# A change to a kernel

A Trainium2 kernel in Tile. Each change is traced through the code before it is run; then its result is given, and at the end why.

## The inputs

From the reference program:

~~~python
D_MODEL = 2048
BATCH = 1
SEQ = 512
DEPTH = 1
NUM_MIXERS = 2
EPS = 1e-6
ATT_HEAD_DIM = 64
ATT_Q_HEADS = D_MODEL // ATT_HEAD_DIM
ATT_KV_HEADS = ATT_Q_HEADS // 8
ATT_GROUP = ATT_Q_HEADS // ATT_KV_HEADS
WINDOW = 128
ATT_BLOCK = WINDOW
ROPE_THETA = 10000.0
QKV_WIDTH = (ATT_Q_HEADS + 2 * ATT_KV_HEADS) * ATT_HEAD_DIM
SSM_D_INNER = 2 * D_MODEL
SSM_HEAD_DIM = 64
SSM_HEADS = SSM_D_INNER // SSM_HEAD_DIM
SSM_GROUPS = 8
SSM_HEADS_PER_GROUP = SSM_HEADS // SSM_GROUPS
SSM_STATE = 128
SSM_CONV = 4
SSM_CHUNK = 256
SSM_CONV_DIM = SSM_D_INNER + 2 * SSM_GROUPS * SSM_STATE
SSM_IN_WIDTH = SSM_D_INNER + SSM_CONV_DIM + SSM_HEADS
SSM_NORM_GROUP = SSM_D_INNER // SSM_GROUPS
D_FF = -(-(8 * D_MODEL) // (3 * 256)) * 256
N_ATTN_LAYERS = (DEPTH + NUM_MIXERS - 1) // NUM_MIXERS
N_SSM_LAYERS = DEPTH // NUM_MIXERS
kernel_name = 'hybrid_swa_sink_mamba2_swiglu'
~~~

The reference program's inputs, by name, type and shape:

~~~text
x: float32 [1, 512, 2048]
positions: int32 [1, 512]
mixer_norm: float32 [1, 2048]
ffn_norm: float32 [1, 2048]
attn_w_qkv: float32 [1, 2048, 2560]
attn_q_norm: float32 [1, 64]
attn_k_norm: float32 [1, 64]
attn_sinks: float32 [1, 32]
attn_w_o: float32 [1, 2048, 2048]
ssm_w_in: float32 [0, 2048, 10304]
ssm_conv_w: float32 [0, 4, 6144]
ssm_conv_b: float32 [0, 6144]
ssm_dt_bias: float32 [0, 64]
ssm_a_log: float32 [0, 64]
ssm_d: float32 [0, 64]
ssm_norm: float32 [0, 4096]
ssm_w_out: float32 [0, 4096, 2048]
ffn_w_gate: float32 [1, 2048, 5632]
ffn_w_up: float32 [1, 2048, 5632]
ffn_w_down: float32 [1, 5632, 2048]
~~~

## The kernel

This version passes the check below. Lines that stand in the diff are not repeated here, as marked.

~~~python
from contextlib import ExitStack
import numpy as np
import concourse.bass as bass
import concourse.tile as tile
from concourse import mybir
from concourse.masks import make_identity
from concourse._compat import with_exitstack
F32 = mybir.dt.float32
F32R = mybir.dt.float32r
I32 = mybir.dt.int32
U8 = mybir.dt.uint8
AF = mybir.ActivationFunctionType
ALU = mybir.AluOpType
AX = mybir.AxisListType
PSUM = bass.MemoryType.PSUM
P = 128
S = 512
D = 2048
NT = S // P
KT = D // P
HD = 64
NKV = 4
GRP = 8
DFF = 5632
EPS = 1e-6
NEG = -3.0e38
TWO_PI = 2.0 * np.pi
def _two_pi_parts():
    parts, rest = [], float(TWO_PI)
    for _ in range(3):
        m, e = np.frexp(rest)
        part = float(np.ldexp(np.floor(m * 256.0), int(e) - 8))
        parts.append(part)
        rest -= part
    parts.append(float(np.float32(rest)))
    return parts
@with_exitstack
def hybrid_layer(ctx, tc, x, positions, inv_freq, mixer_norm, ffn_norm, w_qkv, q_norm, k_norm, sinks,
                 w_o, w_gate, w_up, w_down, out):
    nc = tc.nc
    act, dve, pool, pe = nc.scalar, nc.vector, nc.gpsimd, nc.tensor
    def sb_pool(name, bufs=1, **kw):
        return ctx.enter_context(tc.tile_pool(name=name, bufs=bufs, **kw))
    cp = sb_pool("consts")
    wp = sb_pool("weights")
    hp = sb_pool("acts")
    accA = ctx.enter_context(tc.tile_pool(name="accA", bufs=4, space=PSUM))
    def copy_r(dst, src, scale=None):
        if scale is None:
            act.activation(dst, src, AF.Copy)
        else:
            act.activation(dst, src, AF.Copy, scale=scale)
    def sub(dst, a, b):
        dve.tensor_tensor(dst, a, b, ALU.subtract)
    def rsqrt(dst, src, tmp):
        dve.tensor_scalar(tmp.bitcast(I32), src.bitcast(I32), 1, None, ALU.logical_shift_right)
        dve.tensor_scalar(dst.bitcast(I32), tmp.bitcast(I32), -1.0, float(0x5F3759DF), ALU.mult, ALU.add)
        for _ in range(4):
            dve.tensor_tensor(tmp, dst, dst, ALU.mult)
            dve.scalar_tensor_tensor(tmp, tmp, -0.5, src, ALU.mult, ALU.mult)
            dve.scalar_tensor_tensor(dst, tmp, 1.5, dst, ALU.add, ALU.mult)
    NRAW, NSPL = 3, 3
    wlist = []
# ... lines 64 to 122 stand in the diff
    dve.tensor_copy(identr, ident)
    gains = cp.tile([P, 36], F32, name="gains")
    sink_b = cp.tile([P, 32], F32, name="sink_b")
    nsink = cp.tile([P, 32], F32, name="nsink")
    rstd = cp.tile([P, NT], F32, name="rstd")
    rs2 = cp.tile([P, NT], F32, name="rs2")
    rs8 = cp.tile([P, NT], F32, name="rs8")
    mask = cp.tile([P, P], U8, name="mask")
    negc = cp.tile([P, 1], F32, name="negc")
    halfpi = cp.tile([P, 1], F32, name="halfpi")
    attx = ExitStack()
    ap_ = attx.enter_context(tc.tile_pool(name="att", bufs=1, side="right", reuse_waits="tile"))
    psc = attx.enter_context(tc.tile_pool(name="psc", bufs=1, space=PSUM, side="right", reuse_waits="tile"))
    pst = attx.enter_context(tc.tile_pool(name="pst", bufs=2, space=PSUM, side="right", reuse_waits="tile"))
    xt = hp.tile([P, NT, D], F32, tag="X", name="xt")
    small = ap_.tile([36, P], F32, tag="kc", name="small")
    pos_i = ap_.tile([36, P], I32, tag="vc", name="pos_i")
    act.dma_start(small[0:16, :], mixer_norm.rearrange("(k p) -> k p", p=P))
    act.dma_start(small[16:32, :], ffn_norm.rearrange("(k p) -> k p", p=P))
    act.dma_start(pos_i[32:36, :], positions.rearrange("(t p) -> t p", p=P))
    xv = x.rearrange("(t p) d -> p t d", p=P)
# ... lines 144 to 151 stand in the diff
    act.dma_start(sink_b, sinks.partition_broadcast(P))
    act.dma_start(qg, q_norm.partition_broadcast(P))
    act.dma_start(kg, k_norm.partition_broadcast(P))
    act.dma_start(ifq, inv_freq.partition_broadcast(P))
    dve.tensor_copy(small[32:36, :], pos_i[32:36, :])
    pt = pst.tile([P, 512], F32, tag="t1", name="pt")
# ... lines 158 to 233 stand in the diff
        m3 = tmp.rearrange("p (h d) -> p h d", d=HD)
        pool.tensor_tensor(m3[:, :, 0:32], s3[:, :, 32:64],
                           t2[:, t, 0:32].unsqueeze(1).to_broadcast([P, nh, 32]), ALU.mult)
        pool.tensor_tensor(m3[:, :, 32:64], s3[:, :, 0:32],
                           t2[:, t, 32:64].unsqueeze(1).to_broadcast([P, nh, 32]), ALU.mult)
        dve.tensor_tensor(s3, s3, t1[:, t, :].unsqueeze(1).to_broadcast([P, nh, HD]), ALU.mult)
        dve.tensor_tensor(src, src, tmp, ALU.add)
    def head_factor(dst, ssum, tmpa, tmpb, scale_t, nh):
        v = ssum.rearrange("p (t h) -> p t h", h=nh)
        dve.tensor_tensor(v, v, rs2.unsqueeze(2).to_broadcast([P, NT, nh]), ALU.mult)
        dve.tensor_scalar(ssum, ssum, EPS, None, ALU.add)
        rsqrt(tmpa, ssum, tmpb)
# ... lines 246 to 261 stand in the diff
            dve.tensor_reduce(kss[:, 4 * t:4 * t + 4], sq[:, 0:256].rearrange("p (h d) -> p h d", d=HD),
                              AX.X, ALU.add)
        head_factor(kf, kss, kfa, kfb, rstd, 4)
        for t in range(NT):
            rt = ap_.tile([P, 512], F32, tag="rt", name="rt")
# ... lines 267 to 342 stand in the diff
            if b:
                dve.copy_predicated(p_, mb, sc[:, :, 0:P])
            else:
                dve.copy_predicated(p_, mb, negc.unsqueeze(2).to_broadcast([P, 4, P]))
            mx = ap_.tile([P, 4], F32, tag="mx", name="mx", bufs=3)
# ... lines 348 to 354 stand in the diff
            for h in range(4):
                act.activation(p_[:, h, :], p_[:, h, :], AF.Exp, bias=mx[:, h:h + 1],
                               scale=ff[:, h:h + 1], accum_out=sm[:, h:h + 1])
            act.activation(es, es, AF.Exp)
# ... lines 359 to 366 stand in the diff
            ph = ap_.tile([P, 512], F32R, tag="ph", name="ph", bufs=2)
# ... lines 368 to 495 stand in the diff
                al = fp.tile([P, 512], F32R, tag="al", name="al", bufs=12)
                copy_r(ah, sg[f])
# ... lines 498 to 506 stand in the diff
                        ah, al = acts[2 * kk + k]
                        mm(banks[t], ah[:, ts_], wh[:, k, :], kk == 0 and k == 0, False)
# ... lines 509 to 515 stand in the diff
def kernel(**inputs):
    import concourse.bacc as bacc
    from concourse.bass_utils import run_bass_kernel_spmd
    nc = bacc.Bacc("TRN2", target_bir_lowering=False, num_devices=1)
    inv_freq = (10000.0 ** (-np.arange(0, HD, 2) / float(HD))).astype(np.float32)
    names = [("x", (S, D)), ("positions", (S,)), ("inv_freq", (32,)), ("mixer_norm", (D,)), ("ffn_norm", (D,)),
             ("attn_w_qkv", (D, 2560)), ("attn_q_norm", (HD,)), ("attn_k_norm", (HD,)), ("attn_sinks", (32,)),
             ("attn_w_o", (D, D)), ("ffn_w_gate", (D, DFF)), ("ffn_w_up", (D, DFF)), ("ffn_w_down", (DFF, D))]
    arrays, args = {}, []
    for name, shape in names:
        a = inv_freq if name == "inv_freq" else np.asarray(inputs[name])
        a = np.ascontiguousarray(a).reshape(shape)
# ... lines 528 to 534 stand in the diff
~~~

## The check

Each version is built for the chip and then run in the instruction-level simulator with its race detector on. The run must end, and the outputs must be finite and agree with the reference within bounds. A version can fail by a data race, a semaphore race, a deadlock, NaN or inf, wrong values, a read of memory that it has not written, or a refusal by the build. The simulator fills memory that was never written with NaN and refuses most reads of bytes that still belong to an earlier tile. Tile gives a tile its slot at its first write; tiles of one tag take their slots in the order in which the code first writes them, while other ready work may be reordered; a deadlock over slots is found when the kernel is built.

## Change 1, to the kernel above

~~~diff
--- before.py
+++ after.py
@@ -64,59 +64,74 @@
     def wsrc(ap, k0, c0):
         return ap[k0 * P:(k0 + 2) * P, c0:c0 + 512].rearrange("(k p) n -> p k n", p=P)
     for c0 in (2048, 0, 512, 1024, 1536):
-        for kk in range(8):
-            wlist.append(wsrc(w_qkv, 2 * kk, c0))
-    for c in range(4):
-        for kk in range(8):
-            wlist.append(wsrc(w_o, 2 * kk, 512 * c))
+        wlist += [wsrc(w_qkv, 2 * kk, c0) for kk in range(8)]
+    OORDER = ([(0, kk) for kk in range(6)] + [(1, kk) for kk in range(8)] + [(0, 6), (0, 7)]
+              + [(2, kk) for kk in range(8)] + [(3, kk) for kk in range(8)])
+    wlist += [wsrc(w_o, 2 * kk, 512 * c) for c, kk in OORDER]
+    N_O = 40
+    N_F = len(wlist)
     SUPER = [3, 3, 3, 2]
     s0 = 0
     for ns in SUPER:
         for s in range(s0, s0 + ns):
             for w in (w_gate, w_up):
-                for kk in range(8):
-                    wlist.append(wsrc(w, 2 * kk, 512 * s))
+                wlist += [wsrc(w, 2 * kk, 512 * s) for kk in range(8)]
         for c in range(4):
-            for kk in range(2 * ns):
-                wlist.append(wsrc(w_down, 4 * s0 + 2 * kk, 512 * c))
+            wlist += [wsrc(w_down, 4 * s0 + 2 * kk, 512 * c) for kk in range(2 * ns)]
         s0 += ns
     wtiles = {}
-    st = {"dma": 0, "spl": 0, "use": 0}
-    def w_ahead(upto_dma, upto_spl):
-        while st["dma"] < min(upto_dma, len(wlist)):
+    st = {"dma": 0, "spl": 0}
+    last_o = [None]
+    def w_dma(upto):
+        while st["dma"] < min(upto, len(wlist)):
             i = st["dma"]
             raw = wp.tile([P, 2, 512], F32, tag="wraw", name="wraw", bufs=NRAW)
             nc.sync.dma_start(raw, wlist[i])
             wtiles[i] = raw
             st["dma"] += 1
-        while st["spl"] < min(upto_spl, len(wlist)):
+    def w_split(upto):
+        while st["spl"] < min(upto, len(wlist)):
             i = st["spl"]
             raw = wtiles[i]
-            hi = wp.tile([P, 2, 512], F32R, tag="whi", name="whi", bufs=NSPL)
-            lo = wp.tile([P, 2, 512], F32R, tag="wlo", name="wlo", bufs=NSPL)
+            if N_F - 8 <= i < N_F:
+                p_, tg, nb = last_o[0], "o", 8
+            else:
+                p_, tg, nb = wp, "w", NSPL
+            hi = p_.tile([P, 2, 512], F32R, tag=tg + "hi", name=tg + "hi", bufs=nb)
+            lo = p_.tile([P, 2, 512], F32R, tag=tg + "lo", name=tg + "lo", bufs=nb)
             for k in range(2):
                 copy_r(hi[:, k, :], raw[:, k, :])
                 sub(lo[:, k, :], raw[:, k, :], hi[:, k, :].bitcast(F32))
             wtiles[i] = (hi, lo)
             st["spl"] += 1
-    def next_w():
-        i = st["use"]
-        st["use"] += 1
-        w_ahead(i + 3, i + 3)
-        w_ahead(i + 4, i + 3)
-        return wtiles.pop(i)
+    def w_ahead(i):
+        w_dma(i + 3)
+        w_split(i + 3)
+        w_dma(i + 5)
     def mm(ps, lhsT, rhs, start, stop):
         pe.matmul(ps, lhsT, rhs, start=start, stop=stop, skip_group_check=True)
-    def proj_tok(banks, hi, lo, kbase, wtile, first, last):
-        wh, wl = wtile
+    events = []
+    def ev(t, fn):
+        events.append((t, len(events), fn))
+    def run_events(before):
+        events.sort(key=lambda e: (e[0], e[1]))
+        while events and events[0][0] < before:
+            events.pop(0)[2]()
+    def tok_mm(bank, t, hi, lo, kt, w, k, first, last):
+        ah, al = hi[:, t, kt, :], lo[:, t, kt, :]
+        mm(bank, ah, w[0][:, k, :], first, False)
+        mm(bank, ah, w[1][:, k, :], False, False)
+        mm(bank, al, w[0][:, k, :], False, last)
+    def ev_tile(i, banks, hi, lo, kbase, first, last):
+        ev(i, lambda: w_ahead(i))
         for t in range(NT):
             for k in range(2):
-                kt = kbase + k
-                ah = hi[:, kt, t * P:(t + 1) * P]
-                al = lo[:, kt, t * P:(t + 1) * P]
-                mm(banks[t], ah, wh[:, k, :], first and k == 0, False)
-                mm(banks[t], ah, wl[:, k, :], False, False)
-                mm(banks[t], al, wh[:, k, :], False, last and k == 1)
+                ev(i + (2 * t + k) / 8 + 1e-4,
+                   lambda t=t, k=k: tok_mm(banks()[t], t, hi, lo, kbase + k, wtiles[i], k,
+                                           first and k == 0, last and k == 1))
+        ev(i + 0.999, lambda: wtiles.pop(i))
+    def new_banks(p_):
+        return [p_.tile([P, 512], F32, tag="acc", name=f"acc{t}") for t in range(NT)]
     ident = cp.tile([P, P], F32, name="ident")
     make_identity(nc, ident)
     identr = cp.tile([P, P], F32R, name="identr")
@@ -144,8 +159,8 @@
     for q4 in range(4):
         nc.sync.dma_start(xt[:, :, q4 * 512:(q4 + 1) * 512], xv[:, :, q4 * 512:(q4 + 1) * 512])
         if q4 == 0:
-            w_ahead(1, 0)
-    w_ahead(3, 0)
+            w_dma(1)
+    w_dma(3)
     qg = ap_.tile([P, HD], F32, name="qg")
     kg = ap_.tile([P, HD], F32, name="kg")
     ifq = ap_.tile([P, 32], F32, name="ifq")
@@ -158,76 +173,73 @@
     pe.transpose(pt[:, 0:36], small, ident[0:36, 0:36])
     dve.tensor_copy(gains, pt[:, 0:36])
     pos = gains[:, 32:36]
-    hhi = hp.tile([P, KT, S], F32R, tag="H0", name="hhi")
-    hlo = hp.tile([P, KT, S], F32R, tag="H1", name="hlo")
-    for kt in range(KT):
-        if kt == 2:
-            w_ahead(3, 1)
-        if kt == 4:
-            w_ahead(3, 2)
+    hhi = hp.tile([P, NT, KT, P], F32R, tag="H0", name="hhi")
+    hlo = hp.tile([P, NT, KT, P], F32R, tag="H1", name="hlo")
+    def t4(ap):
+        return ap.rearrange("p (t q) -> p t q", q=P)
+    def x_tr(kt):
         pt = pst.tile([P, 512], F32, tag="t1", name="pt")
         for t in range(NT):
             pe.transpose(pt[:, t * P:(t + 1) * P], xt[:, t, kt * P:(kt + 1) * P], ident)
         g = gains[:, kt:kt + 1]
-        copy_r(hhi[:, kt, :], pt, scale=g)
-        dve.scalar_tensor_tensor(hlo[:, kt, :], pt, g, hhi[:, kt, :].bitcast(F32), ALU.mult, ALU.subtract)
-    def matmul_chunk(pool_, hi, lo, hook=None):
-        banks = [pool_.tile([P, 512], F32, tag="acc", name=f"acc{t}") for t in range(NT)]
-        for kk in range(8):
-            w = next_w()
-            if hook is not None:
-                hook(kk)
-            proj_tok(banks, hi, lo, 2 * kk, w, kk == 0, kk == 7)
-        return banks
-    kvb = matmul_chunk(accA, hhi, hlo)
+        copy_r(hhi[:, :, kt, :], t4(pt), scale=g)
+        dve.scalar_tensor_tensor(hlo[:, :, kt, :], t4(pt), g, hhi[:, :, kt, :].bitcast(F32), ALU.mult, ALU.subtract)
+    for kt in range(KT):
+        ev(kt / 2 - 1.0, lambda kt=kt: x_tr(kt))
     ssq = ap_.tile([P, NT * 4], F32, name="ssq")
-    for t in range(NT):
-        for q4 in range(4):
+    tmp4 = ap_.tile([P, NT], F32, name="tmp4")
+    ms4 = ap_.tile([P, NT], F32, name="ms4")
+    def x_sq(q4):
+        for t in range(NT):
             junk = ap_.tile([P, 512], F32, tag="sq", name="junk")
             act.activation(junk, xt[:, t, q4 * 512:(q4 + 1) * 512], AF.Square,
                            accum_out=ssq[:, t * 4 + q4:t * 4 + q4 + 1])
-    tmp4 = ap_.tile([P, NT], F32, name="tmp4")
-    ms4 = ap_.tile([P, NT], F32, name="ms4")
-    dve.tensor_reduce(ms4, ssq.rearrange("p (t q) -> p t q", q=4), AX.X, ALU.add)
-    dve.tensor_scalar(ms4, ms4, 1.0 / D, EPS, ALU.mult, ALU.add)
-    rsqrt(rstd, ms4, tmp4)
-    dve.tensor_tensor(rs2, rstd, rstd, ALU.mult)
-    dve.tensor_scalar(rs2, rs2, 1.0 / HD, None, ALU.mult)
-    dve.tensor_scalar(rs8, rstd, HD ** -0.5, None, ALU.mult)
-    dve.tensor_scalar(nsink, sink_b, -1.0, None, ALU.mult)
-    mtmp = ap_.tile([P, P], F32, tag="sq", name="mtmp")
-    dve.memset(mtmp, 1.0)
-    pool.affine_select(mtmp, mtmp, [[1, P]], ALU.is_gt, 0.0, base=0, channel_multiplier=-1)
-    dve.tensor_copy(mask, mtmp)
-    dve.memset(negc, NEG)
-    dve.memset(halfpi, float(np.pi / 2))
-    ang = ap_.tile([P, NT, 32], F32, tag="qraw", name="ang", bufs=4)
-    rnd = ap_.tile([P, NT, 32], F32, tag="qraw", name="rnd", bufs=4)
-    sin_ = ap_.tile([P, NT, 32], F32, tag="qraw", name="sin_", bufs=4)
-    cos_ = ap_.tile([P, NT, 32], F32, tag="qraw", name="cos_", bufs=4)
-    dve.tensor_tensor(ang, pos.unsqueeze(2).to_broadcast([P, NT, 32]),
-                      ifq.unsqueeze(1).to_broadcast([P, NT, 32]), ALU.mult)
-    dve.tensor_scalar(rnd, ang, float(1.0 / TWO_PI), None, ALU.mult)
-    dve.tensor_scalar(rnd, rnd, 12582912.0, None, ALU.add)
-    dve.tensor_scalar(rnd, rnd, 12582912.0, None, ALU.subtract)
-    for c in _two_pi_parts():
-        dve.scalar_tensor_tensor(ang, rnd, -c, ang, ALU.mult, ALU.add)
-    pi32 = float(np.nextafter(np.float32(np.pi), np.float32(0)))
-    dve.tensor_scalar(ang, ang, pi32, -pi32, ALU.min, ALU.max)
-    act.activation(sin_, ang, AF.Sin)
-    dve.scalar_tensor_tensor(ang, ang, -1.0, ang, ALU.mult, ALU.max)
-    act.activation(cos_, ang, AF.Sin, scale=-1.0, bias=halfpi)
+    for q4 in range(4):
+        ev(2 + q4 * 1.2, lambda q4=q4: x_sq(q4))
+    def x_stat():
+        dve.tensor_reduce(ms4, ssq.rearrange("p (t q) -> p t q", q=4), AX.X, ALU.add)
+        dve.tensor_scalar(ms4, ms4, 1.0 / D, EPS, ALU.mult, ALU.add)
+        rsqrt(rstd, ms4, tmp4)
+        dve.tensor_tensor(rs2, rstd, rstd, ALU.mult)
+        dve.tensor_scalar(rs2, rs2, 1.0 / HD, None, ALU.mult)
+        dve.tensor_scalar(rs8, rstd, HD ** -0.5, None, ALU.mult)
+        dve.tensor_scalar(nsink, sink_b, -1.0, None, ALU.mult)
+    ev(6.6, x_stat)
     tabs = {}
-    for nm, g in (("q", qg), ("k", kg)):
-        t1 = ap_.tile([P, NT, HD], F32, name=f"t1{nm}")
-        t2 = ap_.tile([P, NT, HD], F32, name=f"t2{nm}")
-        g1 = g[:, 0:32].unsqueeze(1).to_broadcast([P, NT, 32])
-        g2 = g[:, 32:64].unsqueeze(1).to_broadcast([P, NT, 32])
-        dve.tensor_tensor(t1[:, :, 0:32], cos_, g1, ALU.mult)
-        dve.tensor_tensor(t1[:, :, 32:64], cos_, g2, ALU.mult)
-        dve.scalar_tensor_tensor(t2[:, :, 0:32], sin_, -1.0, g2, ALU.mult, ALU.mult)
-        dve.tensor_tensor(t2[:, :, 32:64], sin_, g1, ALU.mult)
-        tabs[nm] = (t1, t2)
+    def tables():
+        mtmp = ap_.tile([P, P], F32, tag="sq", name="mtmp")
+        dve.memset(mtmp, 1.0)
+        pool.affine_select(mtmp, mtmp, [[1, P]], ALU.is_gt, 0.0, base=0, channel_multiplier=-1)
+        dve.tensor_copy(mask, mtmp)
+        dve.memset(negc, NEG)
+        dve.memset(halfpi, float(np.pi / 2))
+        ang = ap_.tile([P, NT, 32], F32, tag="qraw", name="ang", bufs=4)
+        rnd = ap_.tile([P, NT, 32], F32, tag="qraw", name="rnd", bufs=4)
+        sin_ = ap_.tile([P, NT, 32], F32, tag="qraw", name="sin_", bufs=4)
+        cos_ = ap_.tile([P, NT, 32], F32, tag="qraw", name="cos_", bufs=4)
+        dve.tensor_tensor(ang, pos.unsqueeze(2).to_broadcast([P, NT, 32]),
+                          ifq.unsqueeze(1).to_broadcast([P, NT, 32]), ALU.mult)
+        dve.tensor_scalar(rnd, ang, float(1.0 / TWO_PI), None, ALU.mult)
+        dve.tensor_scalar(rnd, rnd, 12582912.0, None, ALU.add)
+        dve.tensor_scalar(rnd, rnd, 12582912.0, None, ALU.subtract)
+        for c in _two_pi_parts():
+            dve.scalar_tensor_tensor(ang, rnd, -c, ang, ALU.mult, ALU.add)
+        pi32 = float(np.nextafter(np.float32(np.pi), np.float32(0)))
+        dve.tensor_scalar(ang, ang, pi32, -pi32, ALU.min, ALU.max)
+        act.activation(sin_, ang, AF.Sin)
+        dve.scalar_tensor_tensor(ang, ang, -1.0, ang, ALU.mult, ALU.max)
+        act.activation(cos_, ang, AF.Sin, scale=-1.0, bias=halfpi)
+        for nm, g in (("q", qg), ("k", kg)):
+            t1 = ap_.tile([P, NT, HD], F32, name=f"t1{nm}")
+            t2 = ap_.tile([P, NT, HD], F32, name=f"t2{nm}")
+            g1 = g[:, 0:32].unsqueeze(1).to_broadcast([P, NT, 32])
+            g2 = g[:, 32:64].unsqueeze(1).to_broadcast([P, NT, 32])
+            dve.tensor_tensor(t1[:, :, 0:32], cos_, g1, ALU.mult)
+            dve.tensor_tensor(t1[:, :, 32:64], cos_, g2, ALU.mult)
+            dve.scalar_tensor_tensor(t2[:, :, 0:32], sin_, -1.0, g2, ALU.mult, ALU.mult)
+            dve.tensor_tensor(t2[:, :, 32:64], sin_, g1, ALU.mult)
+            tabs[nm] = (t1, t2)
+    ev(4.0, tables)
     def rope(src, tmp, nm, t, nh):
         t1, t2 = tabs[nm]
         s3 = src.rearrange("p (h d) -> p h d", d=HD)
@@ -246,16 +258,24 @@
         dve.tensor_tensor(dst.rearrange("p (t h) -> p t h", h=nh),
                           tmpa.rearrange("p (t h) -> p t h", h=nh),
                           scale_t.unsqueeze(2).to_broadcast([P, NT, nh]), ALU.mult)
+    qb = {}
+    for j in range(5):
+        for kk in range(8):
+            i = 8 * j + kk
+            if kk == 0:
+                ev(i, lambda j=j: qb.__setitem__(j, new_banks(accA)))
+            ev_tile(i, lambda j=j: qb[j], hhi, hlo, 2 * kk, kk == 0, kk == 7)
     kc = ap_.tile([P, NT, 256], F32, tag="kc", name="kc")
     vc = ap_.tile([P, NT, 256], F32, tag="vc", name="vc")
     kss = ap_.tile([P, 16], F32, name="kss")
     kfa = ap_.tile([P, 16], F32, name="kfa")
     kfb = ap_.tile([P, 16], F32, name="kfb")
     kf = ap_.tile([P, 16], F32, name="kf")
-    def kv_step():
-        for t in range(NT):
-            copy_r(kc[:, t, :], kvb[t][:, 0:256])
-            copy_r(vc[:, t, :], kvb[t][:, 256:512], scale=rstd[:, t:t + 1])
+    def kv_evac():
+        for t in range(NT):
+            copy_r(kc[:, t, :], qb[0][t][:, 0:256])
+            copy_r(vc[:, t, :], qb[0][t][:, 256:512], scale=rstd[:, t:t + 1])
+    def kv_norm():
         for t in range(NT):
             sq = ap_.tile([P, 512], F32, tag="sq", name="sq")
             act.activation(sq[:, 0:256], kc[:, t, :], AF.Square)
@@ -267,76 +287,87 @@
             rope(kc[:, t, :], rt[:, 0:256], "k", t, 4)
             k3 = kc[:, t, :].rearrange("p (h d) -> p h d", d=HD)
             dve.tensor_tensor(k3, k3, kf[:, 4 * t:4 * t + 4].unsqueeze(2).to_broadcast([P, 4, HD]), ALU.mult)
-    attT = hp.tile([P, KT, S], F32, tag="X", name="attT")
-    def attn_group(g, qb):
-        qraw = []
-        qss = ap_.tile([P, 32], F32, tag="qss", name="qss", bufs=2)
-        for t in range(NT):
-            qr = ap_.tile([P, 512], F32, tag="qraw", name="qraw", bufs=4)
-            copy_r(qr, qb[t])
-            qraw.append(qr)
-        yield
-        dup = [P, NT, 2, HD]
-        def expand(src, nb, tag):
-            s4 = src.unsqueeze(2).to_broadcast([P, nb, 2, HD])
-            if tag == "k":
-                hl = ap_.tile([P, 2 * nb, 2, HD], F32R, tag="qs", name="kx", bufs=2)
-                h, l = hl[:, 0:nb], hl[:, nb:2 * nb]
-            else:
-                h = ap_.tile([P, nb, 2, HD], F32R, tag=tag + "h", name=tag + "h")
-                l = ap_.tile([P, nb, 2, HD], F32R, tag=tag + "l", name=tag + "l")
-            copy_r(h, s4)
-            sub(l, s4, h.bitcast(F32))
-            return h.rearrange("p b c d -> p b (c d)"), l.rearrange("p b c d -> p b (c d)")
-        ke = expand(kc[:, :, g * HD:(g + 1) * HD], NT, "k")
-        kT = []
-        for i in range(2):
-            ptr = pst.tile([P, 512], F32R, tag="t1", name="ptr")
-            for b in range(NT):
-                pe.transpose(ptr[:, b * P:(b + 1) * P], ke[i][:, b, :], identr)
-            kk_ = ap_.tile([P, 512], F32R, tag=f"kT{i}", name=f"kT{i}", bufs=2)
-            copy_r(kk_, ptr.bitcast(F32))
-            kT.append(kk_)
-        yield
+    ev(8.0, kv_evac)
+    ev(8.3, kv_norm)
+    attT = hp.tile([P, NT, KT, P], F32, tag="X", name="attT")
+    vt = {}
+    def expand(src, tag):
+        s3 = src.unsqueeze(1).to_broadcast([P, 2, HD])
+        h = ap_.tile([P, 2, HD], F32R, tag=tag + "h", name=tag + "h")
+        l = ap_.tile([P, 2, HD], F32R, tag=tag + "l", name=tag + "l")
+        copy_r(h, s3)
+        sub(l, s3, h.bitcast(F32))
+        return h.rearrange("p c d -> p (c d)"), l.rearrange("p c d -> p (c d)")
+    def v_block(g, b):
         vg = vc[:, :, g * HD:(g + 1) * HD]
-        vh, vl = expand(vg, NT, "v")
-        dv = ap_.tile([P, 3, HD], F32, tag="dv", name="dv")
-        sub(dv, vg[:, 0:3, :], vg[:, 1:4, :])
-        dh, dl = expand(dv, 3, "vd")
-        for t in range(NT):
-            sq = ap_.tile([P, 512], F32, tag="sq", name="sq")
-            act.activation(sq, qraw[t], AF.Square)
-            dve.tensor_reduce(qss[:, 8 * t:8 * t + 8], sq.rearrange("p (h d) -> p h d", d=HD), AX.X, ALU.add)
-        fa = ap_.tile([P, 32], F32, tag="fa", name="fa")
-        fb = ap_.tile([P, 32], F32, tag="fb", name="fb")
-        f8 = ap_.tile([P, 32], F32, tag="f8", name="f8", bufs=2)
-        head_factor(f8, qss, fa, fb, rs8, 8)
-        yield
-        qTs = {}
-        def prep(b):
+        vt[g, b] = expand(vg[:, b, :], f"v{b}")
+        if b:
+            dv = ap_.tile([P, HD], F32, tag="dv", name="dv")
+            sub(dv, vg[:, b - 1, :], vg[:, b, :])
+            vt[g, b] += expand(dv, f"d{b}")
+    class Group:
+        def __init__(self, g):
+            self.g = g
+            self.qT, self.p, self.pt = {}, {}, {}
+        def evac(self):
+            self.qraw = []
+            for t in range(NT):
+                qr = ap_.tile([P, 512], F32, tag="qraw", name="qraw", bufs=4)
+                copy_r(qr, qb[self.g + 1][t])
+                self.qraw.append(qr)
+        def stat(self):
+            qss = ap_.tile([P, 32], F32, tag="qss", name="qss", bufs=2)
+            for t in range(NT):
+                sq = ap_.tile([P, 512], F32, tag="sq", name="sq")
+                act.activation(sq, self.qraw[t], AF.Square)
+                dve.tensor_reduce(qss[:, 8 * t:8 * t + 8], sq.rearrange("p (h d) -> p h d", d=HD), AX.X, ALU.add)
+            fa = ap_.tile([P, 32], F32, tag="fa", name="fa")
+            fb = ap_.tile([P, 32], F32, tag="fb", name="fb")
+            self.f8 = ap_.tile([P, 32], F32, tag="f8", name="f8", bufs=2)
+            head_factor(self.f8, qss, fa, fb, rs8, 8)
+        def k_exp(self):
+            g = self.g
+            kx = ap_.tile([P, 2, NT, 2, HD], F32R, tag="qs", name="kx", bufs=2)
+            s4 = kc[:, :, g * HD:(g + 1) * HD].unsqueeze(2).to_broadcast([P, NT, 2, HD])
+            copy_r(kx[:, 0], s4)
+            sub(kx[:, 1], s4, kx[:, 0].bitcast(F32))
+            self.kx = kx
+        def k_tr(self):
+            self.kT = []
+            for i in range(2):
+                ptr = pst.tile([P, 512], F32R, tag="t1", name="ptr")
+                for b in range(NT):
+                    pe.transpose(ptr[:, b * P:(b + 1) * P], self.kx[:, i, b].rearrange("p c d -> p (c d)"), identr)
+                kt_ = ap_.tile([P, 512], F32R, tag=f"kT{i}", name=f"kT{i}", bufs=2)
+                copy_r(kt_, ptr.bitcast(F32))
+                self.kT.append(kt_)
+        def q_prep(self, b):
             rt = ap_.tile([P, 512], F32, tag="rt", name="rt")
-            rope(qraw[b], rt, "q", b, GRP)
+            rope(self.qraw[b], rt, "q", b, GRP)
             qs = ap_.tile([P, GRP, 2, HD], F32R, tag="qs", name="qs", bufs=2)
-            q3 = qraw[b].rearrange("p (h d) -> p h d", d=HD)
+            q3 = self.qraw[b].rearrange("p (h d) -> p h d", d=HD)
             copy_r(qs[:, :, 0, :], q3)
             sub(qs[:, :, 1, :], q3, qs[:, :, 0, :].bitcast(F32))
+            self.qs = qs
+        def q_tr(self, b):
             for hf in range(2):
                 ptr = pst.tile([P, 512], F32R, tag="t1", name="ptr")
                 for h in range(4):
                     pe.transpose(ptr[:, h * P:(h + 1) * P],
-                                 qs[:, hf * 4 + h, :, :].rearrange("p c d -> p (c d)"), identr)
+                                 self.qs[:, hf * 4 + h, :, :].rearrange("p c d -> p (c d)"), identr)
                 qT = ap_.tile([P, 512], F32R, tag="qT", name="qT", bufs=3)
                 copy_r(qT, ptr.bitcast(F32))
-                qTs[b, hf] = qT
-        def soft(b, hf):
-            h0 = g * GRP + hf * 4
+                self.qT[b, hf] = qT
+        def soft(self, b, hf):
+            h0 = self.g * GRP + hf * 4
             sc = psc.tile([P, 4, 256], F32, tag="sc", name="sc")
             lo_ = 0 if b else P
+            qT = self.qT.pop((b, hf))
             for h in range(4):
-                q_ = qTs[b, hf][:, h * P:(h + 1) * P]
+                q_ = qT[:, h * P:(h + 1) * P]
                 ks = slice((b - 1) * P + lo_, (b + 1) * P)
-                mm(sc[:, h, lo_:256], q_, kT[0][:, ks], True, False)
-                mm(sc[:, h, lo_:256], q_, kT[1][:, ks], False, True)
+                mm(sc[:, h, lo_:256], q_, self.kT[0][:, ks], True, False)
+                mm(sc[:, h, lo_:256], q_, self.kT[1][:, ks], False, True)
             p_ = ap_.tile([P, 4, P], F32, tag="p", name="p", bufs=3)
             mb = mask.unsqueeze(1).to_broadcast([P, 4, P])
             copy_r(p_, sc[:, :, P:256])
@@ -348,7 +379,7 @@
             sm = ap_.tile([P, 4], F32, tag="sm", name="sm", bufs=3)
             es = ap_.tile([P, 4], F32, tag="es", name="es", bufs=3)
             dve.tensor_reduce(mx, p_, AX.X, ALU.max)
-            ff = f8[:, 8 * b + 4 * hf:8 * b + 4 * hf + 4]
+            ff = self.f8[:, 8 * b + 4 * hf:8 * b + 4 * hf + 4]
             dve.tensor_tensor(mx, mx, ff, ALU.mult)
             dve.scalar_tensor_tensor(mx, mx, -1.0, nsink[:, h0:h0 + 4], ALU.mult, ALU.min)
             dve.tensor_tensor(es, sink_b[:, h0:h0 + 4], mx, ALU.add)
@@ -359,8 +390,9 @@
             dve.tensor_tensor(sm, sm, es, ALU.add)
             dve.reciprocal(sm, sm)
             dve.tensor_tensor(p_, p_, sm.unsqueeze(2).to_broadcast([P, 4, P]), ALU.mult)
-            return p_
-        def pv(b, hf, p_):
+            self.p[b, hf] = p_
+        def p_tr(self, b, hf):
+            p_ = self.p.pop((b, hf))
             pT = pst.tile([P, 512], F32, tag="t1", name="pT")
             for h in range(4):
                 pe.transpose(pT[:, h * P:(h + 1) * P], p_[:, h, :], ident)
@@ -368,128 +400,201 @@
             pl = ap_.tile([P, 512], F32R, tag="pl", name="pl", bufs=2)
             copy_r(ph, pT)
             sub(pl, pT, ph.bitcast(F32))
-            terms = [(vh[:, b, :], ph), (vl[:, b, :], ph), (vh[:, b, :], pl)]
+            pu = []
             if b:
-                pu = []
                 for nm, src in (("uh", ph), ("ul", pl)):
                     u = ap_.tile([P, 512], F32R, tag=nm, name=nm)
-                    pool.affine_select(u.rearrange("p (h q) -> p h q", q=P),
-                                       src.bitcast(F32).rearrange("p (h q) -> p h q", q=P),
-                                       [[0, 4], [-1, P]], ALU.is_gt, 0.0, base=0, channel_multiplier=1)
+                    pool.affine_select(t4(u), t4(src.bitcast(F32)), [[0, 4], [-1, P]], ALU.is_gt, 0.0,
+                                       base=0, channel_multiplier=1)
                     pu.append(u)
-                terms += [(dh[:, b - 1, :], pu[0]), (dl[:, b - 1, :], pu[0]), (dh[:, b - 1, :], pu[1])]
+            self.pt[b, hf] = (ph, pl, pu)
+        def pv(self, b, hf):
+            ph, pl, pu = self.pt.pop((b, hf))
+            v_ = vt[self.g, b]
+            terms = [(v_[0], ph), (v_[1], ph), (v_[0], pl)]
+            if b:
+                terms += [(v_[2], pu[0]), (v_[3], pu[0]), (v_[2], pu[1])]
             po = pst.tile([P, 512], F32, tag="t1", name="po")
             for i, (l_, r_) in enumerate(terms):
                 mm(po, l_, r_, i == 0, i == len(terms) - 1)
             o4 = po.rearrange("p (k c q) -> p k c q", c=2, q=P)
-            kt0 = (g * GRP + hf * 4) // 2
-            copy_r(attT[0:64, kt0:kt0 + 2, b * P:(b + 1) * P], o4[0:64, :, 0, :])
-            copy_r(attT[64:128, kt0:kt0 + 2, b * P:(b + 1) * P], o4[64:128, :, 1, :])
-        units = [(b, hf) for b in range(NT) for hf in range(2)]
-        prep(0)
-        yield
-        ps_ = {0: soft(*units[0])}
-        yield
-        for i, (b, hf) in enumerate(units):
-            if hf == 0 and b + 1 < NT:
-                prep(b + 1)
-            if i + 1 < len(units):
-                ps_[i + 1] = soft(*units[i + 1])
-            pv(b, hf, ps_.pop(i))
-            yield
-    def drain(gen, n):
-        for _ in range(n):
-            next(gen, None)
-    qb = matmul_chunk(accA, hhi, hlo, hook=lambda kk: kv_step() if kk == 0 else None)
-    gens = []
-    for g in range(1, NKV):
-        gen = attn_group(g - 1, qb)
-        drain(gen, 1)
-        qb = matmul_chunk(accA, hhi, hlo, hook=lambda kk, gen=gen: drain(gen, 2))
-        drain(gen, 99)
-    gen = attn_group(3, qb)
-    drain(gen, 1)
-    ahi = hp.tile([P, KT, S], F32R, tag="H0", name="ahi")
-    alo = hp.tile([P, KT, S], F32R, tag="H1", name="alo")
+            kt0 = (self.g * GRP + hf * 4) // 2
+            copy_r(attT[0:64, b, kt0:kt0 + 2, :], o4[0:64, :, 0, :])
+            copy_r(attT[64:128, b, kt0:kt0 + 2, :], o4[64:128, :, 1, :])
+    LAG, PACE = 2.5, 1.0
+    TT, TP = 1.55, 2.3
+    for g in range(NKV):
+        G = Group(g)
+        E = 8 * (g + 2)
+        ev(E, G.evac)
+        ev(E + 0.01, G.stat)
+        ev(E - 3.3, G.k_exp)
+        ev(E - 2.3, G.k_tr)
+        ts0 = E + LAG
+        for b in range(NT):
+            if g == 0:
+                ev(11 + 0.5 * b, lambda b=b: v_block(0, b))
+            else:
+                ev(ts0 - 8 + (2 * b + 1) * PACE + TP + 0.05, lambda g=g, b=b: v_block(g, b))
+            tq = ts0 + 2 * b * PACE - 0.8
+            ev(tq - 1.3, lambda G=G, b=b: G.q_prep(b))
+            ev(tq, lambda G=G, b=b: G.q_tr(b))
+            for hf in range(2):
+                u = ts0 + (2 * b + hf) * PACE
+                ev(u, lambda G=G, b=b, hf=hf: G.soft(b, hf))
+                ev(u + TT, lambda G=G, b=b, hf=hf: G.p_tr(b, hf))
+                ev(u + TP, lambda G=G, b=b, hf=hf: G.pv(b, hf))
+    ATT_END = 40 + LAG + 7 * PACE + TP
+    hdict = {}
     def split_att(kt):
-        copy_r(ahi[:, kt, :], attT[:, kt, :])
-        sub(alo[:, kt, :], attT[:, kt, :], ahi[:, kt, :].bitcast(F32))
+        ah, al = hhi[:, :, kt, :], hlo[:, :, kt, :]
+        copy_r(ah, attT[:, :, kt, :])
+        sub(al, attT[:, :, kt, :], ah.bitcast(F32))
+    for kt in range(8):
+        ev(40.0 + kt / 2 - 0.2 * (kt > 1), lambda kt=kt: split_att(kt))
+    for kt in range(8, 12):
+        ev(max(40.0 + kt / 2 - 0.4, 32 + LAG + 7 * PACE + TP + 0.05), lambda kt=kt: split_att(kt))
+    for kt in range(12, 16):
+        ev(ATT_END + 0.05, lambda kt=kt: split_att(kt))
+    ob, part = {}, []
+    accB = [None]
+    x1 = [None]
+    for n, (c, kk) in enumerate(OORDER):
+        i = N_O + n
+        if c == 3:
+            break
+        if (c, kk) in ((0, 0), (1, 0), (2, 0)):
+            ev(i, lambda c=c: ob.__setitem__(c, new_banks(accA)))
+        if (c, kk) == (0, 6):
+            ev(i, lambda: ob.__setitem__(4, new_banks(accB[0])))
+        bk = 4 if (c == 0 and kk >= 6) else c
+        ev_tile(i, lambda bk=bk: ob[bk], hhi, hlo, 2 * kk, kk == 0 or (c, kk) == (0, 6), kk == 7 or (c, kk) == (0, 5))
+    def part_evac():
+        for t in range(NT):
+            q_ = ap_.tile([P, 512], F32, tag="qraw", name="part", bufs=4)
+            copy_r(q_, ob[0][t])
+            part.append(q_)
+    ev(46.0, part_evac)
+    def att_done():
+        x1[0] = hp.tile([P, NT, D], F32, tag="X", name="x1")
+        for t in range(NT):
+            nc.gpsimd.dma_start(x1[0][:, t, :], xv[:, t, :])
+        for t in range(NT):
+            xs = x1[0][:, t, 0:512]
+            dve.tensor_tensor(xs, xs, part[t], ALU.add)
+        attx.close()
+        accB[0] = ctx.enter_context(tc.tile_pool(name="accB", bufs=4, space=PSUM, side="right", reuse_waits="tile"))
+        last_o[0] = olx.enter_context(tc.tile_pool(name="wo_last", bufs=1, side="right", reuse_waits="tile"))
+    olx = ExitStack()
+    ev(ATT_END + 0.1, att_done)
     ssq2 = cp.tile([P, NT * 4], F32, name="ssq2")
-    x1 = None
-    accB = None
-    for c in range(4):
-        pool_ = accA if c % 2 == 0 else accB
-        if c == 0:
-            def hook(kk):
-                if kk < 6:
-                    drain(gen, 3)
-                    split_att(2 * kk)
-                    split_att(2 * kk + 1)
-                else:
-                    drain(gen, 99)
-                    split_att(2 * kk)
-                    split_att(2 * kk + 1)
-            ob = matmul_chunk(accA, ahi, alo, hook=hook)
-            attx.close()
-            accB = ctx.enter_context(tc.tile_pool(name="accB", bufs=4, space=PSUM, side="right", reuse_waits="tile"))
-            x1 = hp.tile([P, NT, D], F32, tag="X", name="x1")
-            for t in range(NT):
-                nc.gpsimd.dma_start(x1[:, t, :], xv[:, t, :])
-        else:
-            ob = matmul_chunk(pool_, ahi, alo)
-        for t in range(NT):
-            xs = x1[:, t, c * 512:(c + 1) * 512]
-            dve.tensor_tensor(xs, xs, ob[t], ALU.add)
-            act.activation(ob[t], xs, AF.Square, accum_out=ssq2[:, 4 * t + c:4 * t + c + 1])
-    fp = ctx.enter_context(tc.tile_pool(name="ffn", bufs=1, side="right", reuse_waits="tile"))
-    h2hi = hp.tile([P, KT, S], F32R, tag="H0", name="h2hi")
-    h2lo = hp.tile([P, KT, S], F32R, tag="H1", name="h2lo")
+    def o_evac(c, banks, t):
+        xs = x1[0][:, t, c * 512:(c + 1) * 512]
+        dve.tensor_tensor(xs, xs, banks[t], ALU.add)
+        act.activation(banks[t], xs, AF.Square, accum_out=ssq2[:, 4 * t + c:4 * t + c + 1])
+    for c, bk, tm in ((1, 1, 54), (0, 4, 56), (2, 2, 64)):
+        for t in range(NT):
+            ev(tm, lambda c=c, bk=bk, t=t: o_evac(c, ob[bk], t))
+    for t in range(NT + 1):
+        ev(N_F - 8 + 2 * t, lambda t=t: (w_dma(N_F + 4), w_split(N_F + 3)) if t == 2 else None)
+    for n in range(8):
+        ev(N_F - 8 - 5 + n * 0.6, lambda n=n: (w_dma(N_F - 8 + n + 1), w_split(N_F - 8 + n + 1), w_dma(N_F - 8 + n + 3)))
+    xnp = [None]
     ms2 = cp.tile([P, NT], F32, name="ms2")
     r2 = cp.tile([P, NT], F32, name="r2")
     rt2 = cp.tile([P, NT], F32, name="rt2")
-    for t in range(NT):
+    xn = {}
+    def o_last(t):
+        if t == 0:
+            ob[3] = new_banks(accB[0])
+        for kt in range(KT):
+            tok_mm(ob[3][t], t, hhi, hlo, kt, wtiles[N_F - 8 + kt // 2], kt % 2, kt == 0, kt == KT - 1)
+    def norm2(t):
+        o_evac(3, ob[3], t)
         tt = slice(t, t + 1)
         dve.tensor_reduce(ms2[:, tt], ssq2[:, 4 * t:4 * t + 4], AX.X, ALU.add)
         dve.tensor_scalar(ms2[:, tt], ms2[:, tt], 1.0 / D, EPS, ALU.mult, ALU.add)
         rsqrt(r2[:, tt], ms2[:, tt], rt2[:, tt])
-        xn = fp.tile([P, D], F32, tag="xn", name="xn")
-        dve.tensor_scalar(xn, x1[:, t, :], r2[:, tt], None, ALU.mult)
-        for k4 in range(4):
-            pt = accB.tile([P, 512], F32, tag="acc", name="pt2")
-            for k in range(4):
-                kt = 4 * k4 + k
-                pe.transpose(pt[:, k * P:(k + 1) * P], xn[:, kt * P:(kt + 1) * P], ident)
-            for k in range(4):
-                kt = 4 * k4 + k
-                g = gains[:, 16 + kt:17 + kt]
-                hs = h2hi[:, kt, t * P:(t + 1) * P]
-                copy_r(hs, pt[:, k * P:(k + 1) * P], scale=g)
-                dve.scalar_tensor_tensor(h2lo[:, kt, t * P:(t + 1) * P], pt[:, k * P:(k + 1) * P], g,
-                                         hs.bitcast(F32), ALU.mult, ALU.subtract)
-    def feat_chunk(pool_):
-        banks = [pool_.tile([P, 512], F32, tag="acc", name=f"fb{f}") for f in range(4)]
+        xn[t] = hp.tile([P, D], F32, tag="xn", name="xn")
+        dve.tensor_scalar(xn[t][:, 0:1024], x1[0][:, t, 0:1024], r2[:, tt], None, ALU.mult)
+        act.activation(xn[t][:, 1024:2048], x1[0][:, t, 1024:2048], AF.Copy, scale=r2[:, tt])
+    def tr2(t, k4):
+        pt = accB[0].tile([P, 512], F32, tag="acc", name="pt2")
+        for k in range(4):
+            kt = 4 * k4 + k
+            pe.transpose(pt[:, k * P:(k + 1) * P], xn[t][:, kt * P:(kt + 1) * P], ident)
+        for k in range(4):
+            kt = 4 * k4 + k
+            g = gains[:, 16 + kt:17 + kt]
+            hs = hhi[:, t, kt, :]
+            copy_r(hs, pt[:, k * P:(k + 1) * P], scale=g)
+            dve.scalar_tensor_tensor(hlo[:, t, kt, :], pt[:, k * P:(k + 1) * P], g,
+                                     hs.bitcast(F32), ALU.mult, ALU.subtract)
+    fpool = [None]
+    def feat_tile(banks, i, kk, t0, t1):
+        wh, wl = wtiles[i]
+        for f in range(4):
+            fs = slice(f * P, (f + 1) * P)
+            o_ = banks[f][:, t0 * P:t1 * P]
+            for k in range(2):
+                kt = 2 * kk + k
+                mh, ml = hhi[:, t0:t1, kt, :], hlo[:, t0:t1, kt, :]
+                first = kk == 0 and k == 0 and t0 == 0
+                mm(o_, wh[:, k, fs], mh, first, False)
+                mm(o_, wh[:, k, fs], ml, False, False)
+                mm(o_, wl[:, k, fs], mh, False, kk == 7 and k == 1)
+    cur = {"i": N_F}
+    def feat_chunk(pool_, head=False):
+        banks = new_banks(pool_)
         for kk in range(8):
-            wh, wl = next_w()
-            for f in range(4):
-                fs = slice(f * P, (f + 1) * P)
-                for k in range(2):
-                    kt = 2 * kk + k
-                    mm(banks[f], wh[:, k, fs], h2hi[:, kt, :], kk == 0 and k == 0, False)
-                    mm(banks[f], wh[:, k, fs], h2lo[:, kt, :], False, False)
-                    mm(banks[f], wl[:, k, fs], h2hi[:, kt, :], False, kk == 7 and k == 1)
+            i = cur["i"]
+            cur["i"] += 1
+            w_ahead(i)
+            feat_tile(banks, i, kk, 0, NT)
+            del wtiles[i]
         return banks
+    run_events(N_F - 8)
+    gb0 = None
+    for t in range(NT):
+        o_last(t)
+        run_events(N_F - 8 + 2 * t + 1)
+        if t > 0:
+            for k4 in range(4):
+                tr2(t - 1, k4)
+        norm2(t)
+    for n in range(8):
+        del wtiles[N_F - 8 + n]
+    olx.close()
+    run_events(1e9)
+    NH = 2
+    gb0 = new_banks(accA)
+    for kk in range(NH):
+        feat_tile(gb0, N_F + kk, kk, 0, 3)
+    for k4 in range(4):
+        tr2(3, k4)
+    for kk in range(NH):
+        feat_tile(gb0, N_F + kk, kk, 3, 4)
+        del wtiles[N_F + kk]
+    fp = ctx.enter_context(tc.tile_pool(name="ffn", bufs=1, side="right", reuse_waits="tile"))
+    cur["i"] += NH
+    for kk in range(NH, 8):
+        i = cur["i"]
+        cur["i"] += 1
+        w_ahead(i)
+        feat_tile(gb0, i, kk, 0, NT)
+        del wtiles[i]
     ov = out.rearrange("(t p) d -> p t d", p=P)
     nq = len(SUPER)
     for qi, ns in enumerate(SUPER):
         acts = []
         for s in range(ns):
-            gb = feat_chunk(accA)
+            gb = gb0 if qi == 0 and s == 0 else feat_chunk(accA)
             sg = []
             for f in range(4):
                 t_ = fp.tile([P, 512], F32, tag="sg", name="sg", bufs=5)
                 act.activation(t_, gb[f], AF.Silu)
                 sg.append(t_)
-            ub = feat_chunk(accB)
+            ub = feat_chunk(accB[0])
             for f in range(4):
                 dve.tensor_tensor(sg[f], sg[f], ub[f], ALU.mult)
                 ah = fp.tile([P, 512], F32R, tag="ah", name="ah", bufs=12)
@@ -498,9 +603,12 @@
                 sub(al, sg[f], ah.bitcast(F32))
                 acts.append((ah, al))
         for c in range(4):
-            banks = [(accA if c % 2 == 0 else accB).tile([P, 512], F32, tag="acc", name=f"db{t}") for t in range(NT)]
+            banks = new_banks(accA if c % 2 == 0 else accB[0])
             for kk in range(2 * ns):
-                wh, wl = next_w()
+                i = cur["i"]
+                cur["i"] += 1
+                w_ahead(i)
+                wh, wl = wtiles.pop(i)
                 for t in range(NT):
                     ts_ = slice(t * P, (t + 1) * P)
                     for k in range(2):
@@ -509,7 +617,7 @@
                         mm(banks[t], ah[:, ts_], wl[:, k, :], False, False)
                         mm(banks[t], al[:, ts_], wh[:, k, :], False, kk == 2 * ns - 1 and k == 1)
             for t in range(NT):
-                xs = x1[:, t, c * 512:(c + 1) * 512]
+                xs = x1[0][:, t, c * 512:(c + 1) * 512]
                 dve.tensor_tensor(xs, xs, banks[t], ALU.add)
                 if qi == nq - 1:
                     nc.sync.dma_start(ov[:, t, c * 512:(c + 1) * 512], xs)
@@ -528,7 +636,7 @@
         arrays[name + "_in"] = a
         args.append(nc.dram_tensor(name + "_in", shape, mybir.dt.from_np(a.dtype), kind="ExternalInput").ap())
     o = nc.dram_tensor("y_out", (S, D), F32, kind="ExternalOutput").ap()
-    with tile.TileContext(nc, schedule_with_timeline_sim=True) as tc:
+    with tile.TileContext(nc) as tc, tc.manual_schedule(engines={mybir.EngineType.PE}):
         hybrid_layer(tc, *args, o)
     r = run_bass_kernel_spmd(nc, [arrays], core_ids=[0])
     return r.results[0]["y_out"].reshape(1, S, D)
~~~

### Trace

1. The hunks, in order.
 - Weight list: `OORDER` reorders `w_o`, with `N_O = 40` and `N_F = 72`. `w_ahead` is split into `w_dma`/`w_split`. Tiles 64..71 go to tags `ohi`/`olo` (8 slots each).
 - An event list sorted by time; `ev_tile` places the token matmuls.
 - `hhi`/`hlo` become `[P, NT, KT, P]` (tags H0, H1). Transposes, squares, statistics and tables become events.
 - Attention becomes class `Group`. `attT` (tag X) is relaid, and `expand` works per block.
 - `split_att` now writes into `hhi`/`hlo`; `ahi`/`alo` are gone. `part` uses tag `qraw`.
 - `x1`, `accB` and `wo_last` are made in `att_done`. `xn` moves to `hp`.
 - The FFN head is split over tokens 0..2 and 3. The context gets `manual_schedule` on PE.

2. Weight counts. `wlist` has 5*8 = 40 QKV tiles, then 6+8+2+8+8 = 32, so `N_F` = 72.
 - In the setup `w_dma(3)` takes raw tiles 0..2, and at i=0 `w_split(3)` takes split tiles 0..2. `w_dma(5)` reuses raw slots 0 and 1, whose splits are already traced.
 - At i=20, split 22 takes tile 19's slot, last read by matmuls before 20.
 - At i=62, `w_split(65)` reaches tile 64, which needs `last_o[0]`. `ATT_END` = 40+2.5+7+2.3 = 51.8, and `att_done` runs at 51.9.
 - The extra event at 59 already splits 62..64. Those slots wait for tiles 59 and 60, which are split earlier and need nothing from the waiting copies. This closes.

3. Is `hhi` written before the QKV matmuls read it? `x_tr(kt)` is at `kt / 2 - 1.0`. kt=0 is at -1 and kt=1 at -0.5, both before tile 0. kt=15 is at 6.5, before tile 7. Chunks 1..4 read the same data through 39.8751. The statistics at 6.6 follow squares at 2..5.6, and `kv_norm` at 8.3 follows the tables at 4.0. This closes.

4. PSUM slots. `accA` has four. `qb[1]` is named at 8, but its first matmul is at 8.0001, after `kv_evac` at 8.0. `ob[1]` starts at 46.0001, after `part_evac` at 46.0. `ob[4]` starts at 54.0001 in `accB`, opened at 51.9. `ob[2]` starts at 56.0001, after the `ob[1]` evacuation at 54. These close.

5. Can `part_evac` deadlock? `part[3]` wants the slot of group 3's `qraw[3]`. That tile is still read by `q_prep(3)` at 42.5+6-0.8-1.3 = 46.4, later in the trace than 46.0. PE order is fixed, and `ob[1][3]` is first written at 46.7501. `q_prep(3)` needs a `qs` slot freed by `q_tr(1)` at 43.7 and `rt` freed by `q_prep(2)`. No PE instruction beyond 46 is needed, and other engines' ready work may be reordered past the blocked copy. No cycle is shown.

6. Space after attention, in bytes per partition.
 - Constants: about 1888.
 - Weights: 3*3*4096 = 36864.
 - Activations: 3*32768 + 8192 = 106496.
 - `wo_last`: 16*4096 = 65536.
 - Total: 210784, against about 212,800, so it fits by about 2,000.

 During attention the att tags add to about 75040. Without `xn` the total is about 212096, which fits. With `xn` reserved from the start it is about 220288, which does not. `xn` is first written in `norm2(0)`, after `attx.close()`, and a tile gets its slot at its first write. Whether a pool reserves a later tag earlier is not shown, so a refusal stays a risk, not a finding.

7. The in-place reuse of `hhi`: does each `split_att(kt)` come before the output-projection matmul that reads that `kt`? The writes are `ev(40.0 + kt / 2 - 0.2 * (kt > 1), lambda kt=kt: split_att(kt))`. The reads are at `ev(i + (2 * t + k) / 8 + 1e-4,` with `i = 40 + kk` and `kt = 2 * kk + k`.
 - kt=0: split 40.0, first read 40.0001. In order.
 - kt=1: split 40.0+0.5-0 = 40.5. Reads are at 40.1251 (t=0), 40.3751 (t=1), 40.6251 (t=2) and 40.8751 (t=3). The first two precede the write.
 - kt=2: split 40.8, first read 41.0001. In order.
 - kt=3: split 41.3, reads 41.1251 and 41.3751. t=0 is early.
 - kt=5: split 42.3, t=0 read 42.1251, early. kt=7: split 43.3, t=0 read 43.1251, early.
 - kt=9: split 44.1, read 44.1251. In order. kt=11: split 45.1, read 45.1251. In order.
 - kt=12..15: split 51.85, first read 52.0001. In order.

8. What do the early reads return? `run_events` sorts by time, so those matmuls are traced before the split. Dependencies follow trace order: the split becomes a write after that read and waits for it. There is no race and no unwritten byte. The matmul reads what `x_tr` left, gain-scaled `x` for that kt, instead of attention output. In `ob[0]`, block 0 gets four of its twelve kt terms wrong and block 1 gets one. Nothing redoes those products: chunk (0,6),(0,7) covers only kt 12..15. `part` carries the sums into `x1` columns 0..511 for tokens 0..255.

9. The remaining places, briefly. `v_block` for g>0 sits 0.05 after the previous group's last `pv` of that block. `attT` for kt 8..11 is complete at 43.8, before the split at 43.85. In `feat_tile`, `first` is true only at `t0 == 0`. The later part (3,4) has no start flag: per the Trainium skill's PSUM page the first one cleared the whole bank's bits over its quadrants, so columns 384..511 overwrite first. This closes.

10. Weighing. The stale reads of kt 1, 3, 5 and 7 are fixed by the event times and occur on every schedule. They put order-one unnormalised `x` terms into a quarter of a contraction, finite and far beyond rounding. A space refusal for `xn` would come earlier but rests on builder behaviour not shown. The forecast is wrong values.

Verdict before the run: it gives wrong values (chance of passing: 6 in 100).

### Result

The version was refused by the build.

~~~text
ValueError: Not enough space for pool "att" with 73.28125 kb per partition, max_allocated=0 in MemoryType.SB. There was 66 kb per partition left
  Pool allocated at kernel.py:149
  line 640, in kernel: hybrid_layer(tc, *args, o)
~~~

## Trying a fix

Step 6 gave this as a risk: `hp` reserves the 8192-byte `xn` from the start, leaving 66 kb for `att`, which needs 73.28125 kb. A right-side pool opened after `attx.close()` in the unused `xnp` frees 8 kb. Step 7's late splits, a separate fault, are also moved.

~~~diff
--- before.py
+++ after.py
@@ -452,5 +452,5 @@
         sub(al, attT[:, :, kt, :], ah.bitcast(F32))
     for kt in range(8):
-        ev(40.0 + kt / 2 - 0.2 * (kt > 1), lambda kt=kt: split_att(kt))
+        ev(40.0 + kt // 2 - 0.2 * (kt > 1), lambda kt=kt: split_att(kt))
     for kt in range(8, 12):
         ev(max(40.0 + kt / 2 - 0.4, 32 + LAG + 7 * PACE + TP + 0.05), lambda kt=kt: split_att(kt))
@@ -485,4 +485,5 @@
         attx.close()
         accB[0] = ctx.enter_context(tc.tile_pool(name="accB", bufs=4, space=PSUM, side="right", reuse_waits="tile"))
+        xnp[0] = ctx.enter_context(tc.tile_pool(name="xnp", bufs=1, side="right", reuse_waits="tile"))
         last_o[0] = olx.enter_context(tc.tile_pool(name="wo_last", bufs=1, side="right", reuse_waits="tile"))
     olx = ExitStack()
@@ -516,5 +517,5 @@
         dve.tensor_scalar(ms2[:, tt], ms2[:, tt], 1.0 / D, EPS, ALU.mult, ALU.add)
         rsqrt(r2[:, tt], ms2[:, tt], rt2[:, tt])
-        xn[t] = hp.tile([P, D], F32, tag="xn", name="xn")
+        xn[t] = xnp[0].tile([P, D], F32, tag="xn", name="xn")
         dve.tensor_scalar(xn[t][:, 0:1024], x1[0][:, t, 0:1024], r2[:, tt], None, ALU.mult)
         act.activation(xn[t][:, 1024:2048], x1[0][:, t, 1024:2048], AF.Copy, scale=r2[:, tt])
~~~

About 74 kb is then left for 73.28125. Later `xnp` and `wo_last` take 8 + 64 = 72 kb, and `xnp` outlives `wo_last`, so `tr2(3)` still reads live bytes. With `kt // 2`, each split for kt 0 to 7 precedes its first read, after groups 0 and 1 end at 35.8. The margins are thin, and the `qraw` slot wait at 46.0 and the fixed PE order remain untested, but a pass is more likely than not. Chance of passing: 70 in 100.

The patched version passed the check.

The run confirms that the pools fit and the values agree; it was not on a chip. The patch cures the space fault: `xn` no longer shares its pool's lifetime with "att". No run tested either fault's hunks alone, so the harm of the late splits is argued from event times, not shown. The patch gives up some spread of the odd-kt splits, and `xnp` holds its 8 kb beside "ffn" to the end. No other place needs mending.

## Why change 1 failed

A pool's room covers all its tags for as long as the pool is open, whenever each tile is first written; the slot rule governs a tile's wait, not the pool's size. This comes from the message's arithmetic and the passing run. Before the change the tile lay in "ffn", opened after `attx.close()`.

For the splits, dependencies follow trace order: a read traced before a write keeps the old bytes. Before the change the hook split both kt of a tile ahead of its `proj_tok`.

On a chip. The build refuses this version, so no program exists and nothing reaches a chip.

The trace in hindsight. Step 6 formed the right sum but kept it only as a risk: "With `xn` reserved from the start it is about 220288, which does not", then "a tile gets its slot at its first write". It let the slot rule weigh against a refusal, though that rule does not govern a pool's size. The printed code puts `xn` in `hp`, which stays open while "att" is opened beside it. Step 6's total exceeds 208 KiB (212992) by about 7300 bytes; the message's figures give 7456, and the printed lines do not explain the difference. Step 10 then ranked this below the value fault, though a refusal by the build comes first.

Steps 7 and 8 named a second fault: `split_att` for kt 1, 3, 5 and 7 comes after some reads. By the event times it is real; its effect was never run. In the patched version `kt // 2` puts those splits at 40.0, 40.8, 41.8 and 42.8, before the first reads at 40.1251, 41.1251, 42.1251 and 43.1251.

To carry over. When a change adds a tag to a pool, add that tag's full bytes to the sum for every pool open beside it, even where the tile is first written only after the other pool closes.
